# A change to a kernel

A Trainium2 kernel in raw Bass. Each change is traced through the code before it is run; then its result is given, and at the end why.

## The inputs

From the reference program:

~~~python
D_MODEL = 1024
BATCH = 1
SEQ = 512
DEPTH = 2
MIX_WIDTH = D_MODEL
SSM_WIDTH = MIX_WIDTH // 2
POOL_WIDTH = MIX_WIDTH - SSM_WIDTH
SSM_GROUP = 16
SSM_GROUPS = SSM_WIDTH // SSM_GROUP
SSM_STATE = 64
POOL_WINDOWS = (2, 4, 8, 16)
POOL_GROUPS = 4
POOL_GROUP_WIDTH = POOL_WIDTH // POOL_GROUPS
PEER_HEADS = 8
PEER_N_KEYS = 128
PEER_N_EXPERTS = PEER_N_KEYS * PEER_N_KEYS
PEER_KEY_DIM = 256
PEER_HALF = PEER_KEY_DIM // 2
PEER_TOPK = 16
PEER_CHUNK = 128
RMS_EPS = 1e-6
DT_MIN = 1e-3
DT_MAX = 1e-1
kernel_name = 'hybrid_s5_pool_peer'
_drawn_inputs = setup_inputs
def setup_inputs(seed: int = 0) -> dict:
    key = jax.random.key(seed)
    ks = jax.random.split(key, 26)
    f32 = jnp.float32
    def nrm(k, shape, scale):
        return jax.random.normal(k, shape, f32) * scale
    def gain(k, shape):
        return 1.0 + 0.05 * jax.random.normal(k, shape, f32)
    nl, g, p, hh = DEPTH, SSM_GROUPS, SSM_STATE, SSM_GROUP
    x = jax.random.normal(ks[0], (BATCH, SEQ, D_MODEL), f32)
    norm_mix = gain(ks[1], (nl, D_MODEL))
    w_in = nrm(ks[2], (nl, D_MODEL, MIX_WIDTH), D_MODEL ** -0.5)
    a_re = -0.5 + 0.01 * jax.random.normal(ks[3], (nl, g, p), f32)
    a_im = math.pi * jnp.arange(p, dtype=f32) + 0.01 * jax.random.normal(ks[4], (nl, g, p), f32)
    log_dt = jax.random.uniform(ks[5], (nl, g), f32, math.log(DT_MIN), math.log(DT_MAX))
    b_re = nrm(ks[6], (nl, g, p, hh), (2 * hh) ** -0.5)
    b_im = nrm(ks[7], (nl, g, p, hh), (2 * hh) ** -0.5)
    c_re = nrm(ks[8], (nl, g, hh, p), (2 * p) ** -0.5)
    c_im = nrm(ks[9], (nl, g, hh, p), (2 * p) ** -0.5)
    d_skip = nrm(ks[10], (nl, g, hh), 1.0)
    w_glu = nrm(ks[11], (nl, SSM_WIDTH, SSM_WIDTH), SSM_WIDTH ** -0.5)
    b_glu = nrm(ks[12], (nl, SSM_WIDTH), 0.02)
    w_pool = nrm(ks[13], (nl, POOL_GROUPS, POOL_GROUP_WIDTH, POOL_GROUP_WIDTH), POOL_GROUP_WIDTH ** -0.5)
    pool_scale = gain(ks[14], (nl, POOL_WIDTH))
    g_out_ssm = gain(ks[15], (nl, SSM_WIDTH))
    g_out_pool = gain(ks[16], (nl, POOL_WIDTH))
    w_out = nrm(ks[17], (nl, MIX_WIDTH, D_MODEL), MIX_WIDTH ** -0.5)
    norm_ffn = gain(ks[18], (nl, D_MODEL))
    w_q = nrm(ks[19], (nl, D_MODEL, PEER_HEADS * PEER_KEY_DIM), D_MODEL ** -0.5)
    k1 = nrm(ks[20], (nl, PEER_N_KEYS, PEER_HALF), PEER_HALF ** -0.5)
    k2 = nrm(ks[21], (nl, PEER_N_KEYS, PEER_HALF), PEER_HALF ** -0.5)
    u_experts = nrm(ks[22], (nl, PEER_N_EXPERTS, D_MODEL), D_MODEL ** -0.5)
    v_experts = nrm(ks[23], (nl, PEER_N_EXPERTS, D_MODEL), PEER_HEADS ** -0.5)
    norm_final = gain(ks[24], (D_MODEL,))
    return {'x': x, 'norm_mix': norm_mix, 'w_in': w_in, 'a_re': a_re, 'a_im': a_im,
            'log_dt': log_dt, 'b_re': b_re, 'b_im': b_im, 'c_re': c_re, 'c_im': c_im,
            'd_skip': d_skip, 'w_glu': w_glu, 'b_glu': b_glu, 'w_pool': w_pool,
            'pool_scale': pool_scale, 'g_out_ssm': g_out_ssm, 'g_out_pool': g_out_pool,
            'w_out': w_out, 'norm_ffn': norm_ffn, 'w_q': w_q, 'k1': k1, 'k2': k2,
            'u_experts': u_experts, 'v_experts': v_experts, 'norm_final': norm_final}
def setup_inputs(seed=0):
    import zlib
    import numpy as np
    out = dict(_drawn_inputs(seed))
    spreads = {}
    factors = {'a_re': 8.0, 'b_glu': 3.921}
    for name, (base, spread) in spreads.items():
        noise = np.random.default_rng([zlib.crc32(name.encode()), seed]).standard_normal(out[name].shape)
        drawn = base * np.exp(spread * noise) if base else spread * noise
        out[name] = __import__('jax').numpy.asarray(drawn.astype(out[name].dtype))
    for name, factor in factors.items():
        out[name] = (out[name] * factor).astype(out[name].dtype)
    return out
~~~

## The kernel

This version passes the check below. Parts that the changes do not touch are left out, as marked.

~~~python
import math
from contextlib import ExitStack
import concourse.bass as bass
from concourse import mybir
F32 = mybir.dt.float32
I32 = mybir.dt.int32
U32 = mybir.dt.uint32
ALU = mybir.AluOpType
ACT = mybir.ActivationFunctionType
AX_X = mybir.AxisListType.X
P = 128
D = 1024
SEQ = 512
DEPTH = 2
TILES = SEQ // P
STEPS = DEPTH * TILES
KD = D // P
SSM = D // 2
CT = SSM // P
GROUP_CH = 16
STATE = 64
BLOCKS = (SSM // GROUP_CH) * STATE // P
BLOCK_CH = 2 * GROUP_CH
HALF = P // 2
WINDOWS = (2, 4, 8, 16)
HALO = 16
HEADS = 8
KEYS = 128
TOPK = 16
CHOICES = HEADS * TOPK
EXPERTS = KEYS * KEYS
EPS = 1e-6
PAIRS = HEADS // 2
PAIR = 2 * TOPK
SLOTS = 6
WIN_SLOTS = 3
DIAGS = 4
DOTS = 8
LOWEST = -3.0e38
ROUND = 12582912.0
TWO_PI_1 = 6.28125
TWO_PI_2 = 0.0019350051879882812
TWO_PI_3 = 2 * math.pi - TWO_PI_1 - TWO_PI_2
PI_BELOW = 3.1415925
QT, REST, CAND, LEFT, HOT, MISC = 1024, 1536, 1792, 2048, 2304, 2816
LAM_RE, LAM_IM, LOG_DT = 0, BLOCKS, 2 * BLOCKS
G_MIX = 3 * BLOCKS
D_SKIP = G_MIX + KD
B_GLU = D_SKIP + CT
P_SCALE = B_GLU + CT
G_SSM = P_SCALE + CT
G_POOL = G_SSM + CT
PARAMS = G_POOL + CT
BC = BLOCKS * GROUP_CH
def slot_plan():
    short = (-CHOICES % SLOTS) // 2
    while (CHOICES - short * (SLOTS - 2)) % SLOTS:
        short += 1
    full = (CHOICES - short * (SLOTS - 2)) // SLOTS
    rounds = [SLOTS] * (full - full // 4) + [SLOTS - 2] * short + [SLOTS] * (full // 4)
    slot_of = [j for n in rounds for j in range(n)]
    last = {j: j - SLOTS for j in range(SLOTS)}
    taken, takes, turn, turns = 0, [], [], {j: 0 for j in range(SLOTS)}
    for k, j in enumerate(slot_of):
        need = last[j] + 1 + SLOTS
        takes.append(max(0, need - taken))
        taken = max(taken, need)
        last[j] = k
        turn.append(turns[j])
        turns[j] += 1
    takes.append(CHOICES - taken)
    return slot_of, turn, turns, takes
SLOT_OF, TURN, TURNS, FREED = slot_plan()
def build(nc, x, win, wout, wglu, wpool, wq, keys, params, bc, gffn, gfinal, uv, x_state, out):
    ctx = ExitStack()
    with ctx:
        def sb(name, shape, dt=F32):
            return ctx.enter_context(nc.sbuf_tensor(name, shape, dt))
        def sem(name):
            return ctx.enter_context(nc.semaphore(name))
        wq_sb = sb("wq_sb", [P, KD, 2 * HEADS * KEYS])
        wout_sb = sb("wout_sb", [P, KD, D])
        wglu_sb = sb("wglu_sb", [P, CT, SSM])
        wpool_sb = sb("wpool_sb", [P, CT, P])
        keys_sb = sb("keys_sb", [P, 2, KEYS])
        par = sb("par", [P, PARAMS])
        gffn_sb = sb("gffn_sb", [P, D])
        slots = [sb(f"slot{j}", [P, 2 * D]) for j in range(SLOTS)]
        h_dot = sb("h_dot", [P, D])
        rows_of = sb("rows_of", [P, CHOICES], I32)
        gates = sb("gates", [P, CHOICES])
        dots = sb("dots", [P, DOTS])
        gelu_sb = sb("gelu_sb", [P, DOTS])
        diag = sb("diag", [P, DIAGS, P])
        x_pend = sb("x_pend", [P, D])
        x_front = sb("x_front", [P, D])
        h_next = sb("h_next", [P, D])
        hT = sb("hT", [P, KD, P])
        uT = sb("uT", [P, CT, P])
        poolT = sb("poolT", [P, CT, HALO + P])
# ... lines 101 to 113 left out
        hsum = sb("hsum", [P, 2])
        ident = sb("ident", [P, P])
        ones = sb("ones", [P, 1])
        mhalf = sb("mhalf", [P, TILES - 1])
        iota16 = sb("iota16", [P, TOPK])
        invcnt = sb("invcnt", [P, CT, HALO])
        acc = ctx.enter_context(nc.psum_tensor("acc", [P, D], F32))
        bank = ctx.enter_context(nc.psum_tensor("bank", [P, 4, 512], F32))
        ff = ctx.enter_context(nc.psum_tensor("ff", [P, 2, 512], F32))
        win_sb = [work[:, i * D:(i + 1) * D].rearrange("p (k n) -> p k n", k=KD) for i in range(WIN_SLOTS)]
        def piece(a, *shape):
            n = math.prod(shape)
            v = work[:, a:a + n]
            if len(shape) == 2:
                return v.rearrange("p (a b) -> p a b", a=shape[0])
            if len(shape) == 3:
                return v.rearrange("p (a b c) -> p a b c", a=shape[0], b=shape[1])
            return v
        final_in = sem("final_in")
        par_in = sem("par_in")
        bc_in = sem("bc_in")
        weights_in = sem("weights_in")
        wout_in = sem("wout_in")
        wq_in = sem("wq_in")
        x_in = sem("x_in")
        win_in = [sem(f"win_in{i}") for i in range(WIN_SLOTS)]
        row_in = [sem(f"row_in{j}") for j in range(SLOTS)]
        x_stored = sem("x_stored")
        out_stored = sem("out_stored")
        dve_own = sem("dve_own")
        act_own = sem("act_own")
        pool_own = sem("pool_own")
        consts_pe = sem("consts_pe")
        consts_act = sem("consts_act")
        consts_dve = sem("consts_dve")
        slot_free_pool = sem("slot_free_pool")
        idx_pool = sem("idx_pool")
        dot_act = sem("dot_act")
        gates_act = sem("gates_act")
        diag_pe = sem("diag_pe")
        diag_free_act = sem("diag_free_act")
        acc_dve = sem("acc_dve")
        mix_done_sp = sem("mix_done_sp")
        final_sp = sem("final_sp")
        acc_free_pe = sem("acc_free_pe")
        out_sp = sem("out_sp")
        sq_dve = sem("sq_dve")
        ms_pool = sem("ms_pool")
        rstd_dve = sem("rstd_dve")
        xn_pe = sem("xn_pe")
        hTp_dve = sem("hTp_dve")
        hT_pe = sem("hT_pe")
        win_used_sp = sem("win_used_sp")
        projA_act = sem("projA_act")
        projB_act = sem("projB_act")
        halo_act = sem("halo_act")
        uT_pe = sem("uT_pe")
        uT_dve = sem("uT_dve")
        poolT_dve = sem("poolT_dve")
        poolT_pe = sem("poolT_pe")
        bu_dve = sem("bu_dve")
        bu_free_pe = sem("bu_free_pe")
        s_pe = sem("s_pe")
        s_used_dve = sem("s_used_dve")
# ... lines 178 to 208 left out
        def _(sp):
            def load_win(m, layer):
                sp.dma_start(win_sb[m % WIN_SLOTS], win[layer, m]).then_inc(win_in[m % WIN_SLOTS], 16)
            def loads(f, layer, first, begin=False):
                if not begin:
                    sp.wait_ge(mix_done_sp, 1)
                    sp.sem_inc(mix_done_sp, -1)
                load_win(0, layer)
                if not begin:
                    sp.wait_ge(xfront_free_sp, 1)
                    sp.sem_inc(xfront_free_sp, -1)
                src = x_state if layer else x
                row = (f - layer * TILES) * P
                sp.dma_start(x_front[:, :], src[bass.ds(row, P), :]).then_inc(x_in, 16)
                if not begin:
                    sp.wait_ge(front_done_sp, 1)
                    sp.sem_inc(front_done_sp, -1)
# ... lines 226 to 242 left out
            def store(s, layer):
                sp.wait_ge(out_sp, 1)
                sp.sem_inc(out_sp, -1)
                row = (s - layer * TILES) * P
                sp.dma_start(x_state[bass.ds(row, P), :], x_pend[:, :]).then_inc(x_stored, 16)
                sp.wait_ge(x_stored, (s + 1) * 16)
                sp.sem_inc(xpend_free_dve, 1)
# ... lines 250 to 264 left out
            sp.sem_inc(front_done_sp, -1)
            sp.dma_start(final[0], gfinal).then_inc(final_in, 16)
            for t in range(TILES - 1):
                sp.dma_start(final[1 + t], x_state[t * P:(t + 1) * P, :]).then_inc(final_in, 16)
            sp.wait_ge(final_sp, 1)
            sp.sem_inc(final_sp, -1)
            for t in range(TILES - 1):
                sp.dma_start(out[t * P:(t + 1) * P, :], final[1 + t]).then_inc(out_stored, 16)
            sp.wait_ge(out_sp, 1)
            sp.sem_inc(out_sp, -1)
            sp.dma_start(out[(TILES - 1) * P:TILES * P, :], x_pend[:, :]).then_inc(out_stored, 16)
            sp.wait_ge(out_stored, 16 * TILES)
        @block.gpsimd
        def _(pool):
            def power(a, n):
                pool.wait_ge(ms_pool, 1)
                pool.sem_inc(ms_pool, -1)
                nc.gpsimd.tensor_tensor(stat[:, a + n:a + 2 * n], stat[:, a:a + n], mhalf[:, 0:n],
                                        ALU.pow).then_inc(rstd_dve, 1)
            def choices(a, b):
                for k in range(a, b):
                    if k % PAIR == 0:
                        pool.wait_ge(idx_pool, 1)
                        pool.sem_inc(idx_pool, -1)
                    if FREED[k]:
                        pool.wait_ge(slot_free_pool, FREED[k])
                        pool.sem_inc(slot_free_pool, -FREED[k])
                    nc.gpsimd.indirect_dma_start(
                        out=slots[SLOT_OF[k]][:, :], out_offset=None, in_=uv[:, :],
                        in_offset=bass.IndirectOffsetOnAxis(ap=rows_of[:, k:k + 1], axis=0),
                    ).then_inc(row_in[SLOT_OF[k]], 16)
            def step(more):
                if more:
                    choices(0, 14)
                    power(0, 1)
                    choices(14, 95)
                    power(4, 2)
                    choices(95, 103)
                    power(8, 1)
                    choices(103, CHOICES)
                else:
                    choices(0, 64)
                    power(12, TILES - 1)
                    choices(64, CHOICES)
            nc.gpsimd.memset(ident[:, :], 0.0).then_inc(pool_own, 1)
            pool.wait_ge(pool_own, 1)
            pool.sem_inc(pool_own, -1)
            nc.gpsimd.affine_select(out=ident[:, :], in_=ident[:, :], compare_op=ALU.not_equal, fill=1.0,
                                    base=0, pattern=[[-1, P]], channel_multiplier=1)
            nc.gpsimd.memset(ones[:, :], 1.0)
            nc.gpsimd.memset(mhalf[:, :], -0.5)
            nc.gpsimd.iota(iota16[:, :], pattern=[[1, TOPK]], base=0, channel_multiplier=0,
                           allow_small_or_imprecise_dtypes=True).then_inc(pool_own, 1)
            pool.wait_ge(pool_own, 1)
            pool.sem_inc(pool_own, -1)
            pool.sem_inc(consts_pe, 1)
            pool.sem_inc(consts_act, 1)
            pool.sem_inc(consts_dve, 1)
            pool.sem_inc(slot_free_pool, SLOTS)
            power(0, 1)
            power(4, 2)
            power(8, 1)
            for layer in range(DEPTH):
                s0 = layer * TILES
                with pool.Fori(s0, s0 + TILES - 1):
                    step(True)
                if layer + 1 < DEPTH:
                    step(True)
            step(False)
            power(18, 1)
        @block.scalar
        def _(act):
            def choices(a, b):
                for k in range(a, b):
                    d = k % DOTS
                    if k % PAIR == 0:
                        act.wait_ge(gates_act, 1)
                        act.sem_inc(gates_act, -1)
                    act.wait_ge(dot_act, 1)
                    act.sem_inc(dot_act, -1)
                    nc.scalar.activation(gelu_sb[:, d:d + 1], dots[:, d:d + 1], ACT.Gelu).then_inc(act_own, 1)
                    act.wait_ge(act_own, 1)
                    act.sem_inc(act_own, -1)
                    nc.scalar.activation(dots[:, d:d + 1], gelu_sb[:, d:d + 1], ACT.Copy, scale=gates[:, k:k + 1]).then_inc(act_own, 1)
                    act.wait_ge(act_own, 1)
                    act.sem_inc(act_own, -1)
                    act.wait_ge(diag_free_act, 1)
                    act.sem_inc(diag_free_act, -1)
                    nc.scalar.activation(diag[:, k % DIAGS, :], ident[:, :], ACT.Copy, scale=dots[:, d:d + 1]).then_inc(diag_pe, 1)
            def setup(layer):
                act.wait_ge(par_in, 16 * (layer + 1))
                nc.scalar.activation(small[:, 0, :], par[:, LOG_DT:LOG_DT + BLOCKS], ACT.Exp).then_inc(set_dve, 1)
                act.wait_ge(set_act, 1)
                act.sem_inc(set_act, -1)
                nc.scalar.activation(small[:, 3, :], small[:, 1, :], ACT.Exp).then_inc(act_own, 1)
                act.wait_ge(act_own, 1)
                act.sem_inc(act_own, -1)
                nc.scalar.activation(small[:, 4, :], small[:, 2, :], ACT.Sin, scale=0.5)
                nc.scalar.activation(small[:, 5, :], small[:, 2, :], ACT.Sin).then_inc(set_dve, 1)
            def square_x(f):
                act.wait_ge(x_in, 16 * (f + 1))
                nc.scalar.activation(h_next[:, :], x_front[:, :], ACT.Square, accum_out=stat[:, 2:3]).then_inc(sq_dve, 1)
            def ssm_input():
                act.wait_ge(projA_act, 1)
                act.sem_inc(projA_act, -1)
                nc.scalar.activation(uT[:, :, :], bank[:, 2, :].rearrange("p (a b) -> p a b", a=CT), ACT.Copy).then_inc(act_own, 1)
                act.wait_ge(act_own, 1)
                act.sem_inc(act_own, -1)
                act.sem_inc(uT_pe, 1)
                act.sem_inc(uT_dve, 1)
            def pool_input():
                act.wait_ge(projB_act, 1)
                act.sem_inc(projB_act, -1)
                act.wait_ge(halo_act, 1)
                act.sem_inc(halo_act, -1)
                nc.scalar.activation(poolT[:, :, HALO:], bank[:, 3, :].rearrange("p (a b) -> p a b", a=CT), ACT.Copy).then_inc(act_own, 1)
                act.wait_ge(act_own, 1)
                act.sem_inc(act_own, -1)
                act.sem_inc(poolT_dve, 1)
                act.sem_inc(poolT_pe, 1)
            def gelu_y():
                act.wait_ge(y_act, 1)
                act.sem_inc(y_act, -1)
                nc.scalar.activation(uT[:, :, :], uT[:, :, :], ACT.Gelu).then_inc(y1_pe, 1)
            def glu_gate():
                act.wait_ge(glu_act, 1)
                act.sem_inc(glu_act, -1)
                for n in range(CT):
                    last = nc.scalar.activation(piece(n * P, P), ff[:, 1, n * P:(n + 1) * P], ACT.Sigmoid,
                                                bias=par[:, B_GLU + n:B_GLU + n + 1])
                last.then_inc(sg_dve, 1)
            def square_mixed():
                act.wait_ge(xmid_act, 1)
                act.sem_inc(xmid_act, -1)
                nc.scalar.activation(h_next[:, :], x_front[:, :], ACT.Square, accum_out=stat[:, 10:11]).then_inc(sq_dve, 1)
            def h_turned():
                act.wait_ge(hT2_act, 1)
                act.sem_inc(hT2_act, -1)
                nc.scalar.activation(hT[:, :, :].rearrange("p a b -> p (a b)"),
                                     bank[:, 0:2, :].rearrange("p a b -> p (a b)"), ACT.Copy).then_inc(hT2_pe, 1)
            def query(h):
                act.wait_ge(q_act, 1)
                act.sem_inc(q_act, -1)
                nc.scalar.activation(piece(QT + 256 * (h % 2), 256), bank[:, 2 + h % 2, 0:256], ACT.Copy).then_inc(qT_pe, 1)
            def exp_scores(n):
                act.wait_ge(e_act, 1)
                act.sem_inc(e_act, -1)
                nc.scalar.activation(gates[:, n * PAIR:(n + 1) * PAIR], gates[:, n * PAIR:(n + 1) * PAIR], ACT.Exp).then_inc(e_dve, 1)
            def step(f, layer_f, first, more):
# ... lines 414 to 436 left out
                if more:
# ... lines 438 to 457 left out
                    exp_scores(0)
                    choices(120, CHOICES)
                else:
                    choices(29, CHOICES)
            act.wait_ge(consts_act, 1)
            act.sem_inc(consts_act, -1)
            act.sem_inc(diag_free_act, DIAGS - 1)
            square_x(0)
            setup(0)
            ssm_input()
            pool_input()
            gelu_y()
            glu_gate()
            square_mixed()
            h_turned()
            query(0)
            query(1)
            exp_scores(0)
            for layer in range(DEPTH):
                s0 = layer * TILES
                with act.Fori(s0, s0 + TILES - 1) as s:
                    step(s + 1, layer, False, True)
                if layer + 1 < DEPTH:
                    step(s0 + TILES, layer + 1, True, True)
            step(None, None, False, False)
        @block.tensor
        def _(pe):
            def choices(a, b):
                for k in range(a, b):
                    if k == 0:
                        pe.wait_ge(acc_free_pe, 1)
                        pe.sem_inc(acc_free_pe, -1)
                    pe.wait_ge(diag_pe, 1)
                    pe.sem_inc(diag_pe, -1)
                    nc.tensor.matmul(acc[:, 0:512], diag[:, k % DIAGS, :], slots[SLOT_OF[k]][:, D:D + 512],
                                     start=k == 0, stop=k == CHOICES - 1, skip_group_check=True).then_inc(diag_free_act, 1)
                    nc.tensor.matmul(acc[:, 512:1024], diag[:, k % DIAGS, :], slots[SLOT_OF[k]][:, D + 512:2 * D],
                                     start=k == 0, stop=k == CHOICES - 1, skip_group_check=True).then_inc(slot_free_pool, 1)
                if b == CHOICES:
                    pe.drain().then_inc(acc_dve, 1)
            def turn_maps():
                pe.wait_ge(bd_pe, 1)
                pe.sem_inc(bd_pe, -1)
                for ri in range(2):
                    for q in range(CT):
                        last = nc.tensor.transpose(bank[:, ri, q * P:(q + 1) * P],
                                                   h_next[:, ri * 512 + q * P:ri * 512 + (q + 1) * P], ident[:, :])
                last.then_inc(bdT_dve, 1)
            def turn_x():
                pe.wait_ge(xn_pe, 1)
                pe.sem_inc(xn_pe, -1)
                for k in range(KD):
                    last = nc.tensor.transpose(bank[:, k // 4, (k % 4) * P:(k % 4 + 1) * P],
                                               h_next[:, k * P:(k + 1) * P], ident[:, :])
                last.then_inc(hTp_dve, 1)
            def project(f, m):
                if m == 0:
                    pe.wait_ge(hT_pe, 1)
                    pe.sem_inc(hT_pe, -1)
                turns = (KD - m % WIN_SLOTS + WIN_SLOTS - 1) // WIN_SLOTS
                pe.wait_ge(win_in[m % WIN_SLOTS], (f * turns + m // WIN_SLOTS + 1) * 16)
                for k in range(KD):
                    last = nc.tensor.matmul(bank[:, 2 + m // CT, (m % CT) * P:(m % CT + 1) * P],
                                            win_sb[m % WIN_SLOTS][:, k, :], hT[:, k, :], start=k == 0, stop=k == KD - 1)
                    if k == 0 and 1 <= m <= KD - WIN_SLOTS:
# ... lines 523 to 527 left out
            def state_inputs(q):
# ... lines 529 to 536 left out
                for i in range(4):
                    for ri in range(2):
                        last = nc.tensor.matmul(bank[:, i, ri * P:(ri + 1) * P], bT[ri][32 * i:32 * i + 32, q, :],
                                                uT[32 * i:32 * i + 32, q, :], start=True, stop=True)
                last.then_inc(bu_dve, 1)
            def state_outputs(q):
# ... lines 543 to 545 left out
                for i in range(4):
                    for ri in range(2):
                        last = nc.tensor.matmul(ff[32 * i:32 * i + 32, 0, q * P:(q + 1) * P], cw[ri][:, 4 * q + i, :],
                                                work[:, a + ri * 512 + i * P:a + ri * 512 + (i + 1) * P],
                                                start=ri == 0, stop=ri == 1)
# ... lines 551 to 554 left out
            def glu(n):
                if n == 0:
                    pe.wait_ge(y1_pe, 1)
                    pe.sem_inc(y1_pe, -1)
                for k in range(CT):
                    last = nc.tensor.matmul(ff[:, 1, n * P:(n + 1) * P], wglu_sb[:, k, n * P:(n + 1) * P], uT[:, k, :],
                                            start=k == 0, stop=k == CT - 1)
                if n == CT - 1:
                    last.then_inc(glu_act, 1)
            def mix_pools(layer, first):
                pe.wait_ge(pooled_pe, 1)
                pe.sem_inc(pooled_pe, -1)
                if first:
                    pe.wait_ge(weights_in, 16 * 4 * (layer + 1))
                for g in range(CT):
                    last = nc.tensor.matmul(bank[:, 0, g * P:(g + 1) * P], wpool_sb[:, g, :], hT[:, CT + g, :],
                                            start=True, stop=True)
                last.then_inc(poolmix_dve, 1)
            def project_out(half, n, layer, first):
                if half == 1 and n == 0:
                    pe.wait_ge(mixB_pe, 1)
                    pe.sem_inc(mixB_pe, -1)
                    if first:
                        pe.wait_ge(wout_in, 16 * (layer + 1))
                dst = bank[:, 2 + n, :] if half == 1 else ff[:, n, :]
                for k in range(CT):
                    last = nc.tensor.matmul(dst, hT[:, half * CT + k, :], wout_sb[:, half * CT + k, n * 512:(n + 1) * 512],
                                            start=k == 0, stop=k == CT - 1)
                if half == 0 and n == 1:
                    last.then_inc(outA_dve, 1)
            def sums():
                pe.wait_ge(mixA_pe, 1)
                pe.sem_inc(mixA_pe, -1)
                for half, a in ((0, 512), (1, 1536)):
                    for k in range(CT):
                        last = nc.tensor.matmul(bank[:, 1, half:half + 1], work[:, a + k * P:a + (k + 1) * P], ones[:, :],
                                                start=k == 0, stop=k == CT - 1)
                last.then_inc(sums_dve, 1)
            def turn_h():
                pe.wait_ge(h_pe, 1)
                pe.sem_inc(h_pe, -1)
                for k in range(KD):
                    last = nc.tensor.transpose(bank[:, k // 4, (k % 4) * P:(k % 4 + 1) * P],
                                               h_next[:, k * P:(k + 1) * P], ident[:, :])
                last.then_inc(hT2_act, 1)
            def query(h, half):
                for k in range(KD):
                    last = nc.tensor.matmul(bank[:, 2 + h % 2, half * P:(half + 1) * P],
                                            wq_sb[:, k, (2 * h + half) * P:(2 * h + half + 1) * P], hT[:, k, :],
                                            start=k == 0, stop=k == KD - 1)
                if half == 1:
                    last.then_inc(q_act, 1)
            def scores(h, begin=False):
                pe.wait_ge(qT_pe, 1)
                pe.sem_inc(qT_pe, -1)
                if not begin:
                    pe.wait_ge(score_free_pe, 1)
                    pe.sem_inc(score_free_pe, -1)
                for half in range(2):
                    a = QT + 256 * (h % 2) + half * P
                    last = nc.tensor.matmul(ff[:, h % 2, half * P:(half + 1) * P], work[:, a:a + P], keys_sb[:, half, :],
                                            start=True, stop=True)
                last.then_inc(score_dve, 1)
            def step(f, layer_f, first, more):
# ... lines 619 to 630 left out
                scores(HEADS - 1)
                if not more:
                    choices(22, CHOICES)
                    return
                if first:
                    choices(22, 28)
# ... lines 637 to 687 left out
                scores(1)
                choices(112, CHOICES)
            pe.wait_ge(consts_pe, 1)
            pe.sem_inc(consts_pe, -1)
# ... lines 692 to 702 left out
                glu(n)
            mix_pools(0, True)
            project_out(1, 0, 0, True)
            project_out(1, 1, 0, True)
            sums()
            project_out(0, 0, 0, True)
            project_out(0, 1, 0, True)
            turn_h()
            pe.wait_ge(hT2_pe, 1)
            pe.sem_inc(hT2_pe, -1)
            pe.wait_ge(wq_in, 16)
            for h in range(2):
                query(h, 0)
                query(h, 1)
                scores(h, begin=True)
            for layer in range(DEPTH):
                s0 = layer * TILES
                with pe.Fori(s0, s0 + TILES - 1) as s:
                    step(s + 1, layer, False, True)
                if layer + 1 < DEPTH:
                    step(s0 + TILES, layer + 1, True, True)
            step(None, None, False, False)
        @block.vector
        def _(dve):
            V = nc.vector
            def tt(o, a, b, op):
                return V.tensor_tensor(o, a, b, op)
            def choices(s, a, b):
                for k in range(a, b):
                    j = SLOT_OF[k]
                    dve.wait_ge(row_in[j], (s * TURNS[j] + TURN[k] + 1) * 16)
                    V.tensor_tensor_reduce(out=slots[j][:, 0:D], in0=slots[j][:, 0:D], in1=h_dot[:, :],
                                           scale=1.0, scalar=0.0, op0=ALU.mult, op1=ALU.add,
                                           accum_out=dots[:, k % DOTS:k % DOTS + 1]).then_inc(dot_act, 1)
            def mean_square(src, dst, n, width):
                V.tensor_scalar(stat[:, dst:dst + n], stat[:, src:src + n], 1.0 / width, EPS, ALU.mult, ALU.add).then_inc(dve_own, 1)
                dve.wait_ge(dve_own, 1)
                dve.sem_inc(dve_own, -1)
                dve.sem_inc(ms_pool, 1)
            def add_experts():
                dve.wait_ge(acc_dve, 1)
                dve.sem_inc(acc_dve, -1)
                tt(x_pend[:, :], x_pend[:, :], acc[:, :], ALU.add).then_inc(dve_own, 1)
                dve.wait_ge(dve_own, 1)
                dve.sem_inc(dve_own, -1)
                dve.sem_inc(acc_free_pe, 1)
            def handover():
                V.tensor_copy(h_dot[:, :], h_next[:, :]).then_inc(dve_own, 1)
                dve.wait_ge(dve_own, 1)
                dve.sem_inc(dve_own, -1)
            def setup(layer):
                dt, lr, th, r, sh, s1, c1, ar, ai, zr, zi, t = (small[:, i, :] for i in range(12))
                lam_re, lam_im = par[:, LAM_RE:LAM_RE + BLOCKS], par[:, LAM_IM:LAM_IM + BLOCKS]
                dve.wait_ge(set_dve, 1)
                dve.sem_inc(set_dve, -1)
                dve.wait_ge(par_in, 16 * (layer + 1))
                tt(lr, lam_re, dt, ALU.mult)
                tt(th, lam_im, dt, ALU.mult).then_inc(dve_own, 1)
                dve.wait_ge(dve_own, 1)
                dve.sem_inc(dve_own, -1)
                V.tensor_scalar(t, th, 1.0 / (2 * math.pi), ROUND, ALU.mult, ALU.add).then_inc(dve_own, 1)
                dve.wait_ge(dve_own, 1)
                dve.sem_inc(dve_own, -1)
# ... lines 766 to 768 left out
                for part in (TWO_PI_1, TWO_PI_2, TWO_PI_3):
                    V.scalar_tensor_tensor(th, t, -part, th, ALU.mult, ALU.add).then_inc(dve_own, 1)
                    dve.wait_ge(dve_own, 1)
                    dve.sem_inc(dve_own, -1)
                V.tensor_scalar(th, th, PI_BELOW, -PI_BELOW, ALU.min, ALU.max).then_inc(dve_own, 1)
                dve.wait_ge(dve_own, 1)
                dve.sem_inc(dve_own, -1)
# ... lines 776 to 780 left out
                dve.sem_inc(dve_own, -1)
                V.tensor_scalar(c1, c1, -2.0, 1.0, ALU.mult, ALU.add).then_inc(dve_own, 1)
                dve.wait_ge(dve_own, 1)
                dve.sem_inc(dve_own, -1)
# ... lines 785 to 791 left out
                dve.sem_inc(dve_own, -1)
                tt(t, t, sh, ALU.add).then_inc(dve_own, 1)
                dve.wait_ge(dve_own, 1)
                dve.sem_inc(dve_own, -1)
# ... lines 796 to 802 left out
                dve.sem_inc(dve_own, -1)
                tt(zr, zr, sh, ALU.add).then_inc(dve_own, 1)
                dve.wait_ge(dve_own, 1)
                dve.sem_inc(dve_own, -1)
# ... lines 807 to 829 left out
                V.memset(cw[1][:, :, :], 0.0)
                for out_i, (p, q, op) in enumerate(((b_re, b_im, ALU.subtract), (b_im, b_re, ALU.add))):
                    tt(t1, p, zrb, ALU.mult)
                    tt(t2, q, zib, ALU.mult).then_inc(dve_own, 1)
# ... lines 834 to 853 left out
                while n < HALF:
# ... lines 855 to 868 left out
                    dve.sem_inc(dve_own, -1)
                    tt(tab_s[:, :, n:2 * n], m1, m2, ALU.add).then_inc(dve_own, 1)
                    dve.wait_ge(dve_own, 1)
                    dve.sem_inc(dve_own, -1)
# ... lines 873 to 880 left out
            def keep_x():
                dve.wait_ge(xpend_free_dve, 1)
                dve.sem_inc(xpend_free_dve, -1)
                V.tensor_copy(x_pend[:, :], x_front[:, :]).then_inc(dve_own, 1)
                dve.wait_ge(dve_own, 1)
                dve.sem_inc(dve_own, -1)
                dve.sem_inc(xfront_free_sp, 1)
            def square_x():
                dve.wait_ge(sq_dve, 1)
                dve.sem_inc(sq_dve, -1)
                mean_square(2, 0, 1, D)
            def halo(first):
                if first:
                    V.memset(poolT[:, :, 0:HALO], 0.0).then_inc(dve_own, 1)
                    dve.wait_ge(dve_own, 1)
                    dve.sem_inc(dve_own, -1)
                else:
                    V.tensor_copy(poolT[:, :, 0:HALO], poolT[:, :, P:P + HALO]).then_inc(dve_own, 1)
                    dve.wait_ge(dve_own, 1)
                    dve.sem_inc(dve_own, -1)
                dve.sem_inc(halo_act, 1)
            def normed(f):
                dve.wait_ge(rstd_dve, 1)
                dve.sem_inc(rstd_dve, -1)
                dve.wait_ge(x_in, 16 * (f + 1))
                V.tensor_scalar(h_next[:, :], x_front[:, :], stat[:, 1:2], None, ALU.mult).then_inc(xn_pe, 1)
            def turned_x():
                dve.wait_ge(hTp_dve, 1)
                dve.sem_inc(hTp_dve, -1)
                gain = par[:, G_MIX:G_MIX + KD].unsqueeze(2).broadcast_to([P, KD, P])
                tt(hT[:, :, :], bank[:, 0:2, :].rearrange("p a (b c) -> p (a b) c", c=P), gain, ALU.mult).then_inc(hT_pe, 1)
            def tabs(q):
                return [t[:, 4 * q:4 * q + 4, :].unsqueeze(2).broadcast_to([P, 4, 2, HALF]) for t in (tab_c, tab_s)]
            def spaces(q):
                a = (q % 2) * D
                return piece(a, 4, 2, HALF), piece(2048, 4, 2, HALF), piece(a + 512, 4, 2, HALF), piece(2560, 4, 2, HALF)
            def scan(q, half):
                re, re_out, im, im_out = spaces(q)
                for i in range(4):
                    b = 4 * q + i
                    decay = small[:, 3, b:b + 1].broadcast_to([P, HALF])
                    V.tensor_tensor_scan(re_out[:, i, half, :], decay, re[:, i, half, :], state[:, 0, b:b + 1],
                                         ALU.mult, ALU.add)
                    last = V.tensor_tensor_scan(im_out[:, i, half, :], decay, im[:, i, half, :], state[:, 1, b:b + 1],
                                                ALU.mult, ALU.add)
                last.then_inc(dve_own, 1)
                dve.wait_ge(dve_own, 1)
                dve.sem_inc(dve_own, -1)
            def turn_back(q):
# ... lines 930 to 937 left out
                A, B, C, E = spaces(q)
# ... lines 939 to 949 left out
            def first_half(q):
                A, B, C, E = spaces(q)
# ... lines 952 to 963 left out
                tt(state[:, 0, 4 * q:4 * q + 4], hand[:, 0, :], hand[:, 1, :], ALU.subtract)
                tt(state[:, 1, 4 * q:4 * q + 4], hand[:, 2, :], hand[:, 3, :], ALU.add).then_inc(dve_own, 1)
                dve.wait_ge(dve_own, 1)
                dve.sem_inc(dve_own, -1)
            def second_half(q):
                scan(q, 1)
                A, B, C, E = spaces(q)
                tc, ts = tabs(q)
                tt(A, tc, B, ALU.mult)
                tt(C, ts, E, ALU.mult).then_inc(dve_own, 1)
                dve.wait_ge(dve_own, 1)
                dve.sem_inc(dve_own, -1)
            def turn_forth(q):
                A, B, C, E = spaces(q)
# ... lines 978 to 982 left out
                dve.sem_inc(dve_own, -1)
                tt(C, E, B, ALU.add).then_inc(dve_own, 1)
                dve.wait_ge(dve_own, 1)
                dve.sem_inc(dve_own, -1)
# ... lines 987 to 991 left out
            def skip():
                tt(uT[:, :, :], uT[:, :, :], par[:, D_SKIP:D_SKIP + CT].unsqueeze(2).broadcast_to([P, CT, P]), ALU.mult).then_inc(dve_own, 1)
                dve.wait_ge(dve_own, 1)
                dve.sem_inc(dve_own, -1)
            def ssm_output():
                dve.wait_ge(y_dve, 1)
                dve.sem_inc(y_dve, -1)
                tt(uT[:, :, :], uT[:, :, :], ff[:, 0, :].rearrange("p (a b) -> p a b", a=CT), ALU.add).then_inc(y_act, 1)
            L = HALO + P
            sums = [poolT[:, :, :], piece(1024, CT, L), piece(1600, CT - 1, L), piece(2032, CT - 2, L), piece(2320, 1, L)]
            def windows():
                dve.wait_ge(poolT_dve, 1)
                dve.sem_inc(poolT_dve, -1)
                for n, w in enumerate(WINDOWS):
                    lag = w // 2
                    prev = sums[n] if n == 0 else sums[n][:, 1:, :]
                    tt(sums[n + 1][:, :, w - 1:], prev[:, :, w - 1:], prev[:, :, w - 1 - lag:L - lag], ALU.add).then_inc(dve_own, 1)
                    dve.wait_ge(dve_own, 1)
                    dve.sem_inc(dve_own, -1)
# ... lines 1011 to 1024 left out
            def pool_output():
                dve.wait_ge(poolmix_dve, 1)
                dve.sem_inc(poolmix_dve, -1)
                yp = piece(1024, CT, P)
                tt(yp, bank[:, 0, :].rearrange("p (a b) -> p a b", a=CT),
                   par[:, P_SCALE:P_SCALE + CT].unsqueeze(2).broadcast_to([P, CT, P]), ALU.mult).then_inc(dve_own, 1)
                dve.wait_ge(dve_own, 1)
                dve.sem_inc(dve_own, -1)
                tt(piece(1536, CT, P), yp, yp, ALU.mult)
                tt(hT[:, CT:2 * CT, :], yp, par[:, G_POOL:G_POOL + CT].unsqueeze(2).broadcast_to([P, CT, P]),
                   ALU.mult).then_inc(mixB_pe, 1)
            def gated():
                dve.wait_ge(sg_dve, 1)
                dve.sem_inc(sg_dve, -1)
                tt(uT[:, :, :], uT[:, :, :], piece(0, CT, P), ALU.mult).then_inc(dve_own, 1)
                dve.wait_ge(dve_own, 1)
                dve.sem_inc(dve_own, -1)
                tt(piece(512, CT, P), uT[:, :, :], uT[:, :, :], ALU.mult)
                tt(hT[:, 0:CT, :], uT[:, :, :], par[:, G_SSM:G_SSM + CT].unsqueeze(2).broadcast_to([P, CT, P]),
                   ALU.mult).then_inc(mixA_pe, 1)
            def head_squares():
                dve.wait_ge(sums_dve, 1)
                dve.sem_inc(sums_dve, -1)
                V.tensor_scalar(stat[:, 4:6], bank[:, 1, 0:2], 1.0 / SSM, EPS, ALU.mult, ALU.add).then_inc(dve_own, 1)
                dve.wait_ge(dve_own, 1)
                dve.sem_inc(dve_own, -1)
                dve.sem_inc(ms_pool, 1)
            def residual():
# ... lines 1053 to 1056 left out
                V.scalar_tensor_tensor(x_front[:, :], ff[:, :, :].rearrange("p a b -> p (a b)"), stat[:, 6:7],
                                       x_front[:, :], ALU.mult, ALU.add).then_inc(dve_own, 1)
                dve.wait_ge(dve_own, 1)
                dve.sem_inc(dve_own, -1)
                V.scalar_tensor_tensor(x_front[:, :], bank[:, 2:4, :].rearrange("p a b -> p (a b)"), stat[:, 7:8],
                                       x_front[:, :], ALU.mult, ALU.add).then_inc(dve_own, 1)
                dve.wait_ge(dve_own, 1)
                dve.sem_inc(dve_own, -1)
                dve.sem_inc(xmid_act, 1)
                dve.sem_inc(mix_done_sp, 1)
            def square_mixed(layer, first):
                if first:
                    dve.wait_ge(weights_in, 16 * 4 * (layer + 1))
                dve.wait_ge(sq_dve, 1)
                dve.sem_inc(sq_dve, -1)
                mean_square(10, 8, 1, D)
            def normed_mixed():
                dve.wait_ge(rstd_dve, 1)
                dve.sem_inc(rstd_dve, -1)
                V.scalar_tensor_tensor(h_next[:, :], x_front[:, :], stat[:, 9:10], gffn_sb[:, :], ALU.mult, ALU.mult).then_inc(dve_own, 1)
                dve.wait_ge(dve_own, 1)
                dve.sem_inc(dve_own, -1)
                dve.sem_inc(h_pe, 1)
            def top_keys(h):
# ... lines 1081 to 1084 left out
                V.max(v16[:, 0, 0:8], sc[0])
                V.max(v16[:, 1, 0:8], sc[1]).then_inc(dve_own, 1)
                dve.wait_ge(dve_own, 1)
                dve.sem_inc(dve_own, -1)
# ... lines 1089 to 1095 left out
                V.max(v16[:, 0, 8:16], rest[0])
                V.max(v16[:, 1, 8:16], rest[1]).then_inc(dve_own, 1)
                dve.wait_ge(dve_own, 1)
                dve.sem_inc(dve_own, -1)
            def top_pairs(h):
# ... lines 1101 to 1104 left out
                tt(piece(CAND, TOPK, TOPK), v16[:, 0, :].unsqueeze(2).broadcast_to([P, TOPK, TOPK]),
                   v16[:, 1, :].unsqueeze(1).broadcast_to([P, TOPK, TOPK]), ALU.add).then_inc(dve_own, 1)
                dve.wait_ge(dve_own, 1)
                dve.sem_inc(dve_own, -1)
                V.max(best[:, h, 0:8], cand).then_inc(dve_own, 1)
                dve.wait_ge(dve_own, 1)
                dve.sem_inc(dve_own, -1)
# ... lines 1112 to 1114 left out
                dve.sem_inc(dve_own, -1)
                V.max(best[:, h, 8:16], left).then_inc(dve_own, 1)
                dve.wait_ge(dve_own, 1)
                dve.sem_inc(dve_own, -1)
# ... lines 1119 to 1121 left out
            def lookup(n, side):
# ... lines 1123 to 1144 left out
                dve.sem_inc(dve_own, -1)
                V.tensor_reduce(row, hot, AX_X, ALU.add).then_inc(dve_own, 1)
                dve.wait_ge(dve_own, 1)
                dve.sem_inc(dve_own, -1)
            def first_ids(n):
                lookup(n, 0)
                g3 = gates[:, n * PAIR:(n + 1) * PAIR].rearrange("p (h k) -> p h k", h=2)
                tt(g3, best[:, 2 * n:2 * n + 2, :], best[:, 2 * n:2 * n + 2, 0:1].broadcast_to([P, 2, TOPK]), ALU.subtract).then_inc(dve_own, 1)
                dve.wait_ge(dve_own, 1)
                dve.sem_inc(dve_own, -1)
                dve.sem_inc(e_act, 1)
            def second_ids(n, layer):
                lookup(n, 1)
                row0, row1 = piece(MISC + 96, PAIR), piece(MISC + 96 + PAIR, PAIR)
                V.tensor_scalar(row0, row0, float(KEYS), float(layer * EXPERTS), ALU.mult, ALU.add).then_inc(dve_own, 1)
                dve.wait_ge(dve_own, 1)
                dve.sem_inc(dve_own, -1)
                tt(rows_of[:, n * PAIR:(n + 1) * PAIR], row0, row1, ALU.add).then_inc(dve_own, 1)
                dve.wait_ge(dve_own, 1)
                dve.sem_inc(dve_own, -1)
# ... lines 1165 to 1167 left out
                g3 = gates[:, n * PAIR:(n + 1) * PAIR].rearrange("p (h k) -> p h k", h=2)
                V.tensor_reduce(hsum[:, :], g3, AX_X, ALU.add).then_inc(dve_own, 1)
                dve.wait_ge(dve_own, 1)
                dve.sem_inc(dve_own, -1)
# ... lines 1172 to 1178 left out
            def finished_tiles():
                dve.wait_ge(final_in, 16 * TILES)
                for t in range(TILES - 1):
                    V.tensor_tensor_reduce(out=final[4], in0=final[1 + t], in1=final[1 + t], scale=1.0, scalar=0.0,
                                           op0=ALU.mult, op1=ALU.add, accum_out=stat[:, 20 + t:21 + t]).then_inc(dve_own, 1)
                    dve.wait_ge(dve_own, 1)
                    dve.sem_inc(dve_own, -1)
                mean_square(20, 12, TILES - 1, D)
            def scale_finished():
                dve.wait_ge(rstd_dve, 1)
                dve.sem_inc(rstd_dve, -1)
                for t in range(TILES - 1):
                    V.scalar_tensor_tensor(final[1 + t], final[1 + t], stat[:, 15 + t:16 + t], final[0],
                                           ALU.mult, ALU.mult).then_inc(dve_own, 1)
                    dve.wait_ge(dve_own, 1)
                    dve.sem_inc(dve_own, -1)
                dve.sem_inc(final_sp, 1)
# ... lines 1196 to 1311 left out
            for n, w in enumerate(WINDOWS):
                V.tensor_scalar(invcnt[:, n, :], iota16[:, :], 1.0, float(w), ALU.add, ALU.min).then_inc(dve_own, 1)
                dve.wait_ge(dve_own, 1)
                dve.sem_inc(dve_own, -1)
# ... lines 1316 to 1358 left out
            V.tensor_tensor_reduce(out=h_dot[:, :], in0=x_pend[:, :], in1=x_pend[:, :], scale=1.0,
                                   scalar=0.0, op0=ALU.mult, op1=ALU.add, accum_out=stat[:, 23:24]).then_inc(dve_own, 1)
            dve.wait_ge(dve_own, 1)
            dve.sem_inc(dve_own, -1)
            mean_square(23, 18, 1, D)
            dve.wait_ge(rstd_dve, 1)
            dve.sem_inc(rstd_dve, -1)
            V.scalar_tensor_tensor(x_pend[:, :], x_pend[:, :], stat[:, 19:20], final[0], ALU.mult, ALU.mult).then_inc(dve_own, 1)
            dve.wait_ge(dve_own, 1)
            dve.sem_inc(dve_own, -1)
            dve.sem_inc(out_sp, 1)
def kernel(x, norm_mix, w_in, a_re, a_im, log_dt, b_re, b_im, c_re, c_im, d_skip, w_glu, b_glu, w_pool,
# ... lines 1371 to 1379 left out
    def rows(w, k):
        l, d, n = w.shape
        return w.reshape(l, k, d // k, n).transpose(0, 2, 1, 3)
    def states(a):
        return a.reshape(DEPTH, BLOCKS, P).transpose(0, 2, 1)
    def channels(a, k):
        return a.reshape(DEPTH, k, P).transpose(0, 2, 1)
    def maps(a):
        return a.reshape(DEPTH, BLOCKS, P, GROUP_CH).transpose(0, 2, 1, 3).reshape(DEPTH, P, BC)
# ... lines 1389 to 1408 left out
    for name, a in arrays.items():
        a = np.ascontiguousarray(a)
        in_map[f"{name}_dram"] = a
        args.append(nc.dram_tensor(f"{name}_dram", a.shape, F32, kind="ExternalInput").ap())
    args.append(nc.dram_tensor("x_state_dram", (SEQ, D), F32, kind="Internal").ap())
    args.append(nc.dram_tensor("out_dram", (SEQ, D), F32, kind="ExternalOutput").ap())
# ... lines 1415 to 1418 left out
~~~

## The check

Each version is built for the chip and then run in the instruction-level simulator with its race detector on. The run must end, and the outputs must be finite and agree with the reference within bounds. A version can fail by a data race, a semaphore race, a deadlock, NaN or inf, wrong values, a read of memory that it has not written, or a refusal by the build. The simulator fills memory that was never written with NaN and refuses most reads of bytes that still belong to an earlier tile.

## Change 1, to the kernel above

~~~diff
--- before.py
+++ after.py
@@ -52,25 +52,28 @@
 G_POOL = G_SSM + CT
 PARAMS = G_POOL + CT
 BC = BLOCKS * GROUP_CH
+DVE_SUMS = (6, 10, 14, 18, 22, 26, 30, 32, 34, 36, 38, 40, 42, 90, 93, 96)
+SUM_LAG = 2
+DIAG_OF = {k: n % DIAGS for n, k in enumerate(k for k in range(CHOICES) if k not in DVE_SUMS)}
 def slot_plan():
-    short = (-CHOICES % SLOTS) // 2
+    short = 0
     while (CHOICES - short * (SLOTS - 2)) % SLOTS:
         short += 1
     full = (CHOICES - short * (SLOTS - 2)) // SLOTS
     rounds = [SLOTS] * (full - full // 4) + [SLOTS - 2] * short + [SLOTS] * (full // 4)
     slot_of = [j for n in rounds for j in range(n)]
     last = {j: j - SLOTS for j in range(SLOTS)}
-    taken, takes, turn, turns = 0, [], [], {j: 0 for j in range(SLOTS)}
+    taken, by_pe, by_dve, turn, turns = -SLOTS, [], [], [], [0] * SLOTS
     for k, j in enumerate(slot_of):
-        need = last[j] + 1 + SLOTS
-        takes.append(max(0, need - taken))
-        taken = max(taken, need)
+        freed = range(taken, max(taken, last[j] + 1))
+        by_dve.append(sum(c in DVE_SUMS for c in freed))
+        by_pe.append(len(freed) - by_dve[-1])
+        taken = freed.stop
         last[j] = k
         turn.append(turns[j])
         turns[j] += 1
-    takes.append(CHOICES - taken)
-    return slot_of, turn, turns, takes
-SLOT_OF, TURN, TURNS, FREED = slot_plan()
+    return slot_of, turn, turns, by_pe, by_dve
+SLOT_OF, TURN, TURNS, FREED, FREED_DVE = slot_plan()
 def build(nc, x, win, wout, wglu, wpool, wq, keys, params, bc, gffn, gfinal, uv, x_state, out):
     ctx = ExitStack()
     with ctx:
@@ -147,6 +150,8 @@
         consts_act = sem("consts_act")
         consts_dve = sem("consts_dve")
         slot_free_pool = sem("slot_free_pool")
+        slot_free_by_dve_pool = sem("slot_free_by_dve_pool")
+        scale_dve = sem("scale_dve")
         idx_pool = sem("idx_pool")
         dot_act = sem("dot_act")
         gates_act = sem("gates_act")
@@ -289,6 +294,9 @@
                     if FREED[k]:
                         pool.wait_ge(slot_free_pool, FREED[k])
                         pool.sem_inc(slot_free_pool, -FREED[k])
+                    if FREED_DVE[k]:
+                        pool.wait_ge(slot_free_by_dve_pool, FREED_DVE[k])
+                        pool.sem_inc(slot_free_by_dve_pool, -FREED_DVE[k])
                     nc.gpsimd.indirect_dma_start(
                         out=slots[SLOT_OF[k]][:, :], out_offset=None, in_=uv[:, :],
                         in_offset=bass.IndirectOffsetOnAxis(ap=rows_of[:, k:k + 1], axis=0),
@@ -348,9 +356,12 @@
                     nc.scalar.activation(dots[:, d:d + 1], gelu_sb[:, d:d + 1], ACT.Copy, scale=gates[:, k:k + 1]).then_inc(act_own, 1)
                     act.wait_ge(act_own, 1)
                     act.sem_inc(act_own, -1)
+                    if k in DVE_SUMS:
+                        act.sem_inc(scale_dve, 1)
+                        continue
                     act.wait_ge(diag_free_act, 1)
                     act.sem_inc(diag_free_act, -1)
-                    nc.scalar.activation(diag[:, k % DIAGS, :], ident[:, :], ACT.Copy, scale=dots[:, d:d + 1]).then_inc(diag_pe, 1)
+                    nc.scalar.activation(diag[:, DIAG_OF[k], :], ident[:, :], ACT.Copy, scale=dots[:, d:d + 1]).then_inc(diag_pe, 1)
             def setup(layer):
                 act.wait_ge(par_in, 16 * (layer + 1))
                 nc.scalar.activation(small[:, 0, :], par[:, LOG_DT:LOG_DT + BLOCKS], ACT.Exp).then_inc(set_dve, 1)
@@ -487,11 +498,13 @@
                     if k == 0:
                         pe.wait_ge(acc_free_pe, 1)
                         pe.sem_inc(acc_free_pe, -1)
+                    if k in DVE_SUMS:
+                        continue
                     pe.wait_ge(diag_pe, 1)
                     pe.sem_inc(diag_pe, -1)
-                    nc.tensor.matmul(acc[:, 0:512], diag[:, k % DIAGS, :], slots[SLOT_OF[k]][:, D:D + 512],
+                    nc.tensor.matmul(acc[:, 0:512], diag[:, DIAG_OF[k], :], slots[SLOT_OF[k]][:, D:D + 512],
                                      start=k == 0, stop=k == CHOICES - 1, skip_group_check=True).then_inc(diag_free_act, 1)
-                    nc.tensor.matmul(acc[:, 512:1024], diag[:, k % DIAGS, :], slots[SLOT_OF[k]][:, D + 512:2 * D],
+                    nc.tensor.matmul(acc[:, 512:1024], diag[:, DIAG_OF[k], :], slots[SLOT_OF[k]][:, D + 512:2 * D],
                                      start=k == 0, stop=k == CHOICES - 1, skip_group_check=True).then_inc(slot_free_pool, 1)
                 if b == CHOICES:
                     pe.drain().then_inc(acc_dve, 1)
@@ -727,6 +740,11 @@
             V = nc.vector
             def tt(o, a, b, op):
                 return V.tensor_tensor(o, a, b, op)
+            def add_row(k):
+                dve.wait_ge(scale_dve, 1)
+                dve.sem_inc(scale_dve, -1)
+                V.scalar_tensor_tensor(x_pend[:, :], slots[SLOT_OF[k]][:, D:2 * D], dots[:, k % DOTS:k % DOTS + 1],
+                                       x_pend[:, :], ALU.mult, ALU.add).then_inc(slot_free_by_dve_pool, 1)
             def choices(s, a, b):
                 for k in range(a, b):
                     j = SLOT_OF[k]
@@ -734,6 +752,8 @@
                     V.tensor_tensor_reduce(out=slots[j][:, 0:D], in0=slots[j][:, 0:D], in1=h_dot[:, :],
                                            scale=1.0, scalar=0.0, op0=ALU.mult, op1=ALU.add,
                                            accum_out=dots[:, k % DOTS:k % DOTS + 1]).then_inc(dot_act, 1)
+                    if k - SUM_LAG in DVE_SUMS:
+                        add_row(k - SUM_LAG)
             def mean_square(src, dst, n, width):
                 V.tensor_scalar(stat[:, dst:dst + n], stat[:, src:src + n], 1.0 / width, EPS, ALU.mult, ALU.add).then_inc(dve_own, 1)
                 dve.wait_ge(dve_own, 1)
~~~

### Trace

1. The diff in order.
   - Constants: `DVE_SUMS` (16 choices), `SUM_LAG = 2`, and `DIAG_OF`, which numbers the other choices modulo 4.
   - `slot_plan`: `short` starts at 0, frees are split into `FREED` and `FREED_DVE`, and the trailing entry goes.
   - Two new semaphores: `slot_free_by_dve_pool` and `scale_dve`.
   - Pool `choices`: a second wait and decrement before the gather.
   - ACT `choices`: for a listed k, a `scale_dve` increment and `continue`; otherwise diag index `DIAG_OF[k]`.
   - PE `choices`: skips listed k; same diag index.
   - DVE: `add_row(k)` reads slot columns D:2D, `dots` and `x_pend`, and writes `x_pend`; it is called after dot k+2.

2. The slot plan by hand. 128 % 6 = 2, 124 % 6 = 4 and 120 % 6 = 0, so `short` = 2; the old start (-128 % 6)//2 is also 2. `full` = 20, so the rounds are 15 of six (k 0–89), 2 of four (90–97) and 5 of six (98–127). The slots are unchanged.

3. Do the free counts balance?
   - k = 0: last = -6, `taken` = -6, so `freed` = {-6}, one PE free. The initial `SLOTS` increments cover k 0–5, and in later steps -6..-1 stand for 122–127, all PE choices.
   - k = 12: slot 0, last 6, `FREED` 0 and `FREED_DVE` 1.
   - k = 94: slot 0, last 90, two PE frees and one DVE free. k = 102: slot 4, last 88, already taken, so both are 0.
   - k = 127: last 121, `taken` ends at 122. The range -6..121 has 128 entries, 16 of them DVE, hence 112 PE.

   PE posts 112 a step and DVE 16, so the counts balance and six PE frees carry over. Each semaphore has one incrementing engine after setup, and choices are freed in order on it.

4. Can the diag ring slip? 112 PE choices is a multiple of 4, so the next step starts at index 0 again. With `DIAGS - 1` = 3 initial credits, the fifth write needs two first-half matmuls, and the second of those follows the second-half matmul of choice 0. The Trainium skill's TensorE page says MATMULs start and complete in program order, so the buffer is free. Choices 0 and 127 are not listed, so `start` and `stop` survive; the `acc_free_pe` wait stands before the `continue` and the drain after the loop, so they survive too.

5. Are the operands of `add_row` legal and landed? All are SBUF, [128, 1024] with a [128, 1] fp32 scalar, a form already used in `normed_mixed`. The row was waited for through `row_in[j]` before dot k. The scalar is written by the ACT Copy, and ACT waits on `act_own` before `act.sem_inc(scale_dve, 1)`. DVE consumes it with `dve.wait_ge(scale_dve, 1)`. Closed. Columns 0:D, overwritten by the dot, are not read.

6. Could `dots[k % DOTS]` be overwritten too early? Dot k+8 lands in a later slot turn. In six-slot rounds its gather needs choice k+2 freed. Either a PE matmul or an `add_row` of k+2 frees it, and both follow ACT's work on k+2. For a listed k, the reader `add_row(k)` sits before dot k+8 on DVE and its free precedes gather k+6. Closed for these rounds.

7. Deadlock through the lag? `add_row(k)` waits for ACT on k, after dots k+1 and k+2 have been issued. Gather k+2 does not need slot k. In the short rounds gather 94 needs 90, freed after dot 92; gather 97 needs 93, freed after dot 95; gather 100 needs 96, freed after dot 98. No cycle appears here. Whether ACT's and DVE's interleaving inside `step` could make one is partly left out; not guessed. Where `keep_x` stands against `add_row(6)` is also left out.

8. Successive writes of `x_pend`: does anything order `add_row(k')` after `add_row(k)` has written? Each instruction reads and writes all of `x_pend`, and its only completion signal is `.then_inc(slot_free_by_dve_pool, 1)`, waited for by Pool. No `dve_own` wait follows, unlike `add_experts`, which updates the same buffer and then waits. The Vector engine page of the Trainium skill states that the pipeline flush is not a data-visibility fence and a same-engine read after write needs a semaphore, though an intervening DVE op removed the staleness measured on the chip. An indirect path must therefore be sought.

9. Gap 4, 6 then 10: `add_row(10)` follows dot 12. Dot 12 waits for its row, whose gather takes `FREED_DVE[12]` = 1, posted by `add_row(6)`. The chain DVE, Pool, DMA, DVE orders the pair. The same holds for 10 to 14 and on to 26 to 30.

10. Gap 3 in the short rounds: `add_row(93)` follows dot 95, and gather 94 needed `add_row(90)`. Dot 94 precedes `add_row(93)`, so the pair is ordered. 93 to 96 is ordered likewise through gather 97 and dot 97, before dot 98. The jump 42 to 90 is wide, with many slot turns between.

11. Gap 2, 32 then 34. The DVE order is dot 34, `add_row(32)`, dot 35, dot 36, `add_row(34)`.
    - Dot 35: slot 5, its gather needs 29, a PE free.
    - Dot 36: slot 0, its gather needs 30, so it proves `add_row(30)`, not 32. The free of 32 is first needed by gather 38.
    - `scale_dve` for 34: ACT needs `dot_act` of dot 34, which stands before `add_row(32)`.
    - ACT's earlier diag credits rest on PE work on lower choices.

    None of these waits descends from completion of `add_row(32)`. The same holds for 34/36, 36/38, 38/40 and 40/42, and for 30/32 unless the `gates_act` wait at k = 32 helps.

12. Could other DVE work supply a wait between these dots? The DVE step is left out. The closing step prints ACT `choices(29, CHOICES)`, PE `choices(22, CHOICES)` and Pool `choices(0, 64)` before `power(12, ...)`, so no interleaved work shows on those three queues from 30 to 42. `choices` itself contains no `dve_own` wait, so a run through this range meets the unordered pairs.

13. The tail: `add_experts` waits for `acc_dve`, which descends from PE on 127, ACT on 127 and dot 127, a DVE instruction well after `add_row(96)`. That read is ordered.

14. Weighing. Slot counts, diag ring, scalar hand-over and the lag hold on the printed lines. The fault met first is the chain of `x_pend` updates at choices 32 to 42: one reads and rewrites 4 KiB per partition that the preceding one wrote, with no semaphore path between. The values may still come out right, as two dots lie between, but a race detector should report the pair. The remaining doubt is whether it accepts DVE queue order or a hidden step line supplies a wait. A data race on `x_pend` is expected.

Verdict before the run: it fails with a data race (chance of passing: 27 in 100).

### Result

The version failed with a data race.

~~~text
RaceCondition: Single-core race (core 0)
READ(x_pend) without proper synchronization with prior op WRITE(x_pend) which is DVE instruction #542, but this READ is only synchronized with DVE instructions through #541.
Prior Instruction I-13530 : DVE TensorScalarPtr out=[dt.float32@x_pend_set:[[1024, 128], [1, 1024]]] in=[dt.float32@slot0_set+1024:[[2048, 128], [1, 1024]], dt.float32@dots_set+6:[[8, 128], [1, 1]], dt.float32@x_pend_set:[[1024, 128], [1, 1024]]] op0=AluOpType.mult reverse0=False op1=AluOpType.add reverse1=False apply_transpose=False is_tensor_scalar_addr=False is_scalar_tensor_tensor=True is_tensor_tensor_scan=False negate_second_output=False  update:S[slot_free_by_dve_pool]++1
Current Instruction I-13541 : DVE TensorScalarPtr out=[dt.float32@x_pend_set:[[1024, 128], [1, 1024]]] in=[dt.float32@slot2_set+1024:[[2048, 128], [1, 1024]], dt.float32@dots_set:[[8, 128], [1, 1]], dt.float32@x_pend_set:[[1024, 128], [1, 1024]]] op0=AluOpType.mult reverse0=False op1=AluOpType.add reverse1=False apply_transpose=False is_tensor_scalar_addr=False is_scalar_tensor_tensor=True is_tensor_tensor_scan=False negate_second_output=False  update:S[slot_free_by_dve_pool]++1
~~~

## Trying a fix

Step 11 found it. I-13530, DVE #542, is `add_row(30)` (`slot0`, `dots` column 6); I-13541 is `add_row(32)` (`slot2`, `dots` column 0), synchronized only through #541. The repair must order every `x_pend` update, so a `dve_own` wait belongs in `add_row` itself.

~~~diff
--- before.py
+++ after.py
@@ -745,5 +745,8 @@
                 dve.sem_inc(scale_dve, -1)
                 V.scalar_tensor_tensor(x_pend[:, :], slots[SLOT_OF[k]][:, D:2 * D], dots[:, k % DOTS:k % DOTS + 1],
-                                       x_pend[:, :], ALU.mult, ALU.add).then_inc(slot_free_by_dve_pool, 1)
+                                       x_pend[:, :], ALU.mult, ALU.add).then_inc(dve_own, 1)
+                dve.wait_ge(dve_own, 1)
+                dve.sem_inc(dve_own, -1)
+                dve.sem_inc(slot_free_by_dve_pool, 1)
             def choices(s, a, b):
                 for k in range(a, b):
~~~

Each `add_row` now finishes before DVE continues, so every pair from 30/32 to 40/42 is ordered. The slot is released only after that wait, still once per listed choice, so Pool's 16 frees balance. `dve_own` returns to zero; the new wait depends only on the preceding DVE instruction and can add no cycle. The remaining risk is a fault beyond choice 32, above all the left-out placing of `keep_x` or a stall in the interleaving. Chance of passing: 85 in 100.

The patched version passed the check.

The pass bears out the forecast: no later race, stall or misplaced `keep_x` showed; the patched version was not run on a chip. It cures the fault and keeps all 16 listed choices on the Vector engine. The wait stands after all 16 `add_row` calls, though on the printed lines only the six pairs from 30/32 to 40/42 lacked order.

## Why change 1 failed

The rule that decides is that a same-engine read after write with no explicit drain between needs a semaphore; queue order does not supply it. It comes from the message and from the Vector engine page of the Trainium skill. Before the change, the printed writes of `x_pend` by the Vector engine, in `keep_x`, in `add_experts` and in the closing scaling by `stat[:, 19:20]`, were each followed by a wait on `dve_own`.

On a chip, the skill reports that one intervening DVE op removed the measured staleness. Two dots intervene here, so harm is unlikely and mainly the checker objects; not run.

The trace in hindsight. The verdict was right. Step 8 raised the missing wait, and step 11 decided it by showing that a gap of two outruns the slot frees.

Step 14 is false in "the fault met first is the chain of `x_pend` updates at choices 32 to 42": the message's operands give 30 and 32.

Step 11 left that pair open "unless the `gates_act` wait at k = 32 helps"; the result shows it does not. The result also settles that the checker does not accept DVE queue order. The other gap-two pairs have the same form but are not named by the message.

Steps 7, 12 and 14 note left-out or hidden step lines; the finding did not need them. The recounted frees, slots and diag credits hold, and the patched version passed with them unchanged.

To carry over. When an accumulation moves to the Vector engine as repeated in-place updates of one buffer, check for each pair of consecutive updates that some wait before the second descends from the completion of the first, or of a later compute instruction on that engine, or that an explicit drain stands between them. A free posted to another engine orders them only if it returns before the next update, which here depended on the gap between listed choices.
